# A change to a kernel

A Trainium2 kernel in Tile. Each change is traced through the code before it is run; then its result is given, and at the end why.

## The inputs

From the reference program:

~~~python
D_MODEL = 1024
BATCH = 1
SEQ = 256
DEPTH = 1
D_CONV = D_MODEL
CONV_WIDTH = 3
N_HEADS = 16
HEAD_DIM = 64
D_ATTN = N_HEADS * HEAD_DIM
ATTN_PATTERNS = ((128, 1), (512, 4), (2048, 16))
QB = 128
IN_COLS = 4 * D_CONV + 4 * D_ATTN + 2 * D_MODEL
EPS = 1e-6
DEPTH_2 = 2
N_MEM = 256
MAIN_W = 3 * D_MODEL // 4
N_HEADS_2 = MAIN_W // HEAD_DIM
MEM_HEADS = 4
MEM_W = D_MODEL - MAIN_W
MEM_HEAD_DIM = MEM_W // MEM_HEADS
MIX_W = MAIN_W + MEM_W
NSA_KV_HEADS = 1
NSA_KV_W = NSA_KV_HEADS * HEAD_DIM
CMP_LEN = 32
CMP_STRIDE = 16
CMP_HIDDEN = 4 * HEAD_DIM
SLC_BLOCK = 64
SLC_TOPK = 16
WINDOW = 512
NSA_Q_CHUNK = 64
FORCE_SCORE = 1.0e4
MOBA_BLOCK = 256
MOBA_TOPK = 3
MOBA_Q_CHUNK = 8
REL_BUCKETS = 32
REL_MAX_DIST = 128
D_FF = 2816
CONV_W = 3
N_A = DEPTH_2 // 2
N_B = DEPTH_2 - N_A
ALPHA = (2.0 * DEPTH_2) ** 0.25
BETA = (8.0 * DEPTH_2) ** -0.25
LN_EPS = 1e-5
NEG_INF = -1e30
TINY = 1e-30
A_IN = sum(A_IN_SIZES)
B_IN_SIZES = (MAIN_W, MEM_W)
B_IN = sum(B_IN_SIZES)
def setup_inputs(seed=0):
    out = dict(first_inputs(seed))
    for name, value in second_inputs(seed + 1).items():
        if name != "x":
            out[name + "_2"] = value
    return out
def setup_inputs(seed=0):
    import zlib
    import numpy as np
    out = dict(_drawn_inputs(seed))
    spreads = {}
    factors = {'norm_g': 3.77,
     'b_merge': 8.0,
     'final_g': 2.834,
     'a_cmp_pe_k_2': 8.0,
     'a_cmp_w1_k_2': 3.04,
     'a_cmp_w2_k_2': 3.168,
     'a_cmp_pe_v_2': 5.93,
     'a_w_mem_kv_2': 2.859,
     'b_w_mem_kv_2': 2.878,
     'ffn_conv_b_2': 8.0}
    for name, (base, spread) in spreads.items():
        noise = np.random.default_rng([zlib.crc32(name.encode()), seed]).standard_normal(out[name].shape)
        drawn = base * np.exp(spread * noise) if base else spread * noise
        out[name] = jnp.asarray(drawn.astype(out[name].dtype))
    for name, factor in factors.items():
        out[name] = (out[name] * factor).astype(out[name].dtype)
    return out
~~~

## The kernel

This version passes the check below. Parts that the changes do not touch are left out, as marked.

~~~python
import math
from contextlib import ExitStack, nullcontext
import numpy as np
import concourse.bass as bass
import concourse.tile as tile
from concourse import mybir
from concourse._compat import with_exitstack
F32 = mybir.dt.float32
F32R = mybir.dt.float32r
AF = mybir.ActivationFunctionType
OP = mybir.AluOpType
AX = mybir.AxisListType
S = 256
D = 1024
KD = D // 128
H1 = 16
H2 = 12
DFF = 2816
MF = DFF // 128
NCMP = 15
ALPHA = 4.0 ** 0.25
LN_EPS = 1e-5
RMS_EPS = 1e-6
NEG = -1e30
TINY = 1e-30
BIG = 3e38
GELU_C = math.sqrt(2.0 / math.pi)
KO = {"o": [0, 1, 2, 3, 4, 5, 6, 7], "a": [6, 7, 0, 1, 2, 3, 4, 5], "b": [6, 7, 0, 1, 2, 3, 4, 5]}
OUT_ORDER = [(0, 0), (2, 0), (0, 1), (2, 1), (1, 0), (1, 1), (3, 0), (3, 1)]
TOK_FIRST = (False, True)
def ffn_order(l):
    tok = TOK_FIRST[l]
    o = [("fx", 0), ("fx", 1)] if tok else []
    for m in range(MF):
        o += [("fa", m)] if m > 1 or not tok else []
        o += [("fb", m)]
        if 1 <= m < MF - 2:
            o.append(("fo", m - 1))
    return o + [("fo", m) for m in range(MF - 3, MF)]
# ... lines 40 to 67 left out
def pack(inp):
    def colw(w, c0, n=128):
        return w[:, c0:c0 + n].reshape(KD, 128, n).transpose(1, 0, 2)
    def colx(w, c0, i, ko=None):
        ko = list(range(8)) if ko is None else ko
        a = w[:, c0:c0 + 256].reshape(KD, 128, 256)
        return a[ko[4 * i:4 * i + 4]].transpose(1, 0, 2)
# ... lines 75 to 142 left out
def alibi_tiles():
    p = np.arange(128)[:, None]
    j = np.arange(256)[None, :]
    dl = 128 + p - j
    c = ((dl >= 0) & (dl <= 128)).astype(np.float64) + ((dl >= 0) & (dl % 4 == 0)) \
        + ((dl >= 0) & (dl % 16 == 0))
    slopes = np.exp2(-8.0 * np.arange(1, H1 + 1) / H1)
    out = np.empty((128, H1, 256), np.float32)
    for h in range(H1):
        b = -slopes[h] * dl + np.log(np.maximum(c, 1.0))
        out[:, h] = np.where(c > 0, b, NEG)
    return out
def bucket_onehot():
    n = np.arange(256)
    nf = np.maximum(n, 1).astype(np.float32)
    large = 16 + (np.log(nf / np.float32(16)) / np.float32(math.log(128 / 16))
                  * np.float32(16)).astype(np.int32)
    bk = np.where(n < 16, n, np.minimum(large, 31))
    oh = np.zeros((33, 384), np.float32)
    for i in range(384):
        d = 255 - i
        oh[bk[d] if d >= 0 else 32, i] = 1.0
    return oh
def feat_vecs(inp):
    g = {k: np.asarray(v) for k, v in inp.items()}
    def fm(a):
        a = a.reshape(-1, a.shape[-1] // 128, 128)
        return a.transpose(2, 1, 0).reshape(128, -1)
# ... lines 171 to 179 left out
FV_N = 504
def select_mat():
    m = np.zeros((128, 32), np.float32)
    for p in range(128):
        m[p, p % 32] = 1.0
    return m
@with_exitstack
def tile_net(ctx, tc, wpack, x, gvec, normg, fvec, alibi, onehot, relb, sel, out):
    nc = tc.nc
    PE, DVE, ACT, POOL, SP = nc.tensor, nc.vector, nc.scalar, nc.gpsimd, nc.sync
    UNITS = plan()
    RB, HB, LA = 5, 6, 9
    PRI = 600
    LOW = 64
    NWARM = 12
    const = ctx.enter_context(tc.tile_pool(name="const", bufs=1))
    wp = ctx.enter_context(tc.tile_pool(name="wp", bufs=1))
    big = ctx.enter_context(tc.tile_pool(name="big", bufs=1))
    wk = ctx.enter_context(tc.tile_pool(name="wk", bufs=3))
    ps = ctx.enter_context(tc.tile_pool(name="ps", bufs=2, space=bass.MemoryType.PSUM))
    scratch = nc.dram_tensor("rel_rows", (H2, 128, 384), F32, kind="Internal").ap()
    raw, hl = {}, {}
    st = {"dma": 0, "prep": 0, "ptr": 0, "hold": []}
    def issue_after(ins):
        return tc.issue_after(ins.ins) if ins is not None else nullcontext()
    def is_raw(i):
        return UNITS[i][0] in ("w1k", "w1v")
    def dma_to(n):
        while st["dma"] <= min(n, len(UNITS) - 1):
            i = st["dma"]
            raw[i] = wp.tile([128, 1024], F32, name="raw", tag="raw", bufs=RB)
            SP.dma_start(raw[i], wpack[i])
            st["dma"] += 1
    def at(*name):
        return UNITS.index(name)
# ... lines 215 to 219 left out
    def pair(i):
        for k in free:
            if free[k] and any(a <= i < b for a, b in spans.get(k, [(0, len(UNITS))])):
                free[k] -= 1
                kind[i] = k
                if k == "w":
                    return [wp.tile([128, 1024], F32R, name=n, tag=n, bufs=HB) for n in ("whi", "wlo")]
                t = big.tile([128, 2, 1024], F32R, name="w" + k[:2], tag=k[:2], bufs=2)
                return [t[:, 0, :], t[:, 1, :]]
# ... lines 229 to 247 left out
    def take(*name):
        i = st["ptr"]
        assert UNITS[i] == name, (UNITS[i], name)
        st["ptr"] += 1
        prep_to(i + LA)
        if is_raw(i):
            return i, raw[i]
        return i, hl[i]
    def drop(i):
        if is_raw(i):
            del raw[i]
            dma_to(i + RB)
        else:
            del hl[i]
            free[kind.pop(i)] += 1
    def view(w, kind):
        if kind == "W":
            return w.rearrange("p (k c) -> p k c", k=8)
        if kind == "X":
            return w.rearrange("p (k c) -> p k c", k=4)
        return w
    def mm_w(out_ps, w, X):
        hi, lo = view(w[0], "W"), view(w[1], "W")
        xh, xl = X
        n = 0
        for k in range(8):
            PE.matmul(out_ps, hi[:, k], xh[k], start=(k == 0), stop=False)
            PE.matmul(out_ps, lo[:, k], xh[k], start=False, stop=False)
        for k in range(8):
            PE.matmul(out_ps, hi[:, k], xl[k], start=False, stop=(k == 7))
    def mm_x(out_ps, w, X, ks, tb, start, stop):
        hi, lo = view(w[0], "X"), view(w[1], "X")
        xh, xl = X
        t = slice(128 * tb, 128 * tb + 128)
        for n, k in enumerate(ks):
            PE.matmul(out_ps, xh[k][:, t], hi[:, n], start=(start and n == 0), stop=False)
            PE.matmul(out_ps, xh[k][:, t], lo[:, n], start=False, stop=False)
        for n, k in enumerate(ks):
            PE.matmul(out_ps, xl[k][:, t], hi[:, n], start=False, stop=(stop and n == len(ks) - 1))
    def bank(tag, shape=(128, 512)):
        return ps.tile(list(shape), F32, name=tag, tag=tag, bufs=2)
    def tmp(tag, bufs=2, dt=F32, n=256):
        return wk.tile([128, n], dt, name=tag, tag=tag, bufs=bufs)
    ident = const.tile([128, 128], F32, name="ident")
# ... lines 292 to 294 left out
    fv = const.tile([128, FV_N], F32, name="fv")
    selm = const.tile([128, 32], F32, name="selm")
    ohs = wk.tile([128, 512], F32, name="P", tag="P", bufs=4)[0:33, 0:384]
    rls = const.tile([33, H2], F32, name="rls")
    mhalf = const.tile([128, 1], F32, name="mhalf")
    POOL.memset(mhalf, -0.5)
    xt = big.tile([128, 2, D], F32, name="xt")
    gb = None
    def load_gb(rows, late=False):
        t = big.tile([128, 2, D], F32, name="gb", tag="gb")
        if late:
            behind(t[:, 0, 0:1])
        for i, r in enumerate(rows):
            POOL.dma_start(t[:, i, :], bass.AP(tensor=gvec.tensor, offset=gvec.offset + r * D,
                                               ap=[[0, 128], [1, D]]))
        return t
    XT = (big.tile([128, KD, S], F32R, name="xth"), big.tile([128, KD, S], F32R, name="xtl"))
    SA = [big.tile([128, KD, S], F32R, name=n, tag="sa", bufs=2) for n in ("sah", "sal")]
    def ksl(t):
        return [t[:, k, :] for k in range(KD)]
    Xk = (ksl(XT[0]), ksl(XT[1]))
    Ak = (ksl(SA[0]), ksl(SA[1]))
    def stat(name, n=1):
        return wk.tile([128, n], F32, name=name, tag=name, bufs=4)
    bst = {}
    def chunk_stats(tb, q, h, n=1):
        if q == 0:
            bst[tb] = stat("bst", 24)
        for i in range(q, q + n):
            DVE.bn_stats(bst[tb][:, 6 * i:6 * i + 6], h[:, 256 * i:256 * i + 256])
    def rstd_of(tb, rms, eps):
        mv = stat("mv", 2)
        DVE.bn_aggr(mv, bst[tb].rearrange("p (a b) -> p a b", a=4))
        v = stat("var")
        if rms:
            DVE.scalar_tensor_tensor(v, mv[:, 0:1], mv[:, 0:1], mv[:, 1:2], op0=OP.mult, op1=OP.add)
            DVE.tensor_scalar(v, v, eps, None, op0=OP.add)
        else:
            DVE.tensor_scalar(v, mv[:, 1:2], eps, None, op0=OP.add)
        r = stat("rstd")
        pw = POOL.tensor_tensor(r, v, mhalf, OP.pow)
        return mv, r, pw
    def split_out(dst, k, src):
        ACT.activation(dst[0][:, k, :], src, AF.Copy)
        DVE.tensor_tensor(dst[1][:, k, :], src, dst[0][:, k, :].bitcast(F32), OP.subtract)
    for tb in range(2):
        for c in (slice(0, 512), slice(512, 1024)):
            SP.dma_start(xt[:, tb, c], x[128 * tb:128 * tb + 128, c])
    dma_to(RB - 1)
    ng = const.tile([128, KD], F32, name="ng")
# ... lines 345 to 347 left out
    def fill_mem(l, what):
        ids, X = [], ([], [])
        def part(i):
            n, w = take("mem", i)
            ids.append(n)
            for j in range(2):
                wv = view(w[j], "X")
                X[j].extend(wv[:, k] for k in range(4))
        part(0)
        if "k" in what:
            t = big.tile([128, 2, 256], F32, name="kmT", tag="kmT")
            kmT[l] = t
            for m in range(2):
                p = bank("mm")[:, 0:256]
                n, w = take("km%d" % l, m)
                hi, lo = view(w[0], "W"), view(w[1], "W")
                for h in range(2):
# ... lines 365 to 367 left out
                    for k in ks:
                        PE.matmul(p, hi[:, k], X[0][k], start=(k == 0), stop=False)
                        PE.matmul(p, lo[:, k], X[0][k], start=False, stop=False)
                    for k in ks:
                        PE.matmul(p, hi[:, k], X[1][k], start=False, stop=(k == 7))
                drop(n)
                ACT.activation(t[:, m, :], p, AF.Copy)
        if "v" in what:
            t = big.tile([128, 2, 256], F32, name="vmt", tag="vmt")
            vmt[l] = t
            p = [bank("mm")[:, 0:256] for _ in range(2)]
            for i in range(2):
                n, w = take("vm%d" % l, i)
                for tb in range(2):
                    mm_x(p[tb], w, X, range(4 * i, 4 * i + 4), tb, i == 0, i == 1)
                drop(n)
                if i == 0 and "k" not in what:
                    part(1)
            for tb in range(2):
                ACT.activation(t[:, tb, :], p[tb], AF.Copy)
        for i in ids:
            drop(i)
    Tq = {}
    def load_T(kind, qd):
        t = big.tile([128, 4, 256], F32, name="Tq", tag="Tq", bufs=2)
        if kind == 1:
            behind(t[:, 0, 0:1])
            POOL.dma_start(t, alibi[:, 4 * qd:4 * qd + 4, :])
        else:
            for i in range(4):
                h = 4 * qd + i
                POOL.dma_start(t[:, i, :], bass.AP(tensor=scratch.tensor,
                                                   offset=scratch.offset + h * 128 * 384 + 127,
                                                   ap=[[383, 128], [1, 256]]))
        Tq[kind, qd] = t
    def causal_item(heads, brs, T, v_of, gate, pre_pv, done, room=None):
        nb = len(brs)
        e = {}
        def s1():
            e["nm"] = stat("nm", 4 * nb).rearrange("p (t h b) -> p t h b", t=2, h=2)
            e["sm"] = stat("sm", 4 * nb).rearrange("p (t h b) -> p t h b", t=2, h=2)
            for b in range(nb):
                p = [bank("s"), bank("s")]
                for t, (c0, c1, k1) in enumerate(((0, 128, 128), (128, 384, 256))):
                    for hi, (r, q, kk, ti) in enumerate(heads):
                        PE.matmul(p[hi][:, c0:c1], q[r, 128 * t:128 * t + 128], kk[b][r, 0:k1],
                                  start=True, stop=True)
                for hi, (r, q, kk, ti) in enumerate(heads):
                    P = room[hi, b] if room else wk.tile([128, 512], F32, name="P", tag="P", bufs=4)
                    e["P", hi, b] = P
                    for tb, (c0, c1, j0) in enumerate(((0, 128, 128), (128, 384, 0))):
                        DVE.tensor_tensor_reduce(out=P[:, c0:c1], in0=p[hi][:, c0:c1], in1=T[:, ti, j0:256],
                                                 scale=-1.0, scalar=BIG, op0=OP.add, op1=OP.min,
                                                 accum_out=e["nm"][:, tb, hi, b:b + 1])
                    for tb, (c0, c1) in enumerate(((0, 128), (128, 384))):
                        ACT.activation(P[:, c0:c1], P[:, c0:c1], AF.Exp, scale=-1.0,
                                       bias=e["nm"][:, tb, hi, b:b + 1],
                                       accum_out=e["sm"][:, tb, hi, b:b + 1])
        def mid():
            sm = e["sm"]
            DVE.reciprocal(sm, sm)
            if gate is not None:
                DVE.tensor_tensor(sm, sm, gate, OP.mult)
            for hi in range(2):
                for b in range(nb):
                    P = e["P", hi, b]
                    for tb, (c0, c1) in enumerate(((0, 128), (128, 384))):
                        DVE.tensor_scalar(P[:, c0:c1], P[:, c0:c1], sm[:, tb, hi, b:b + 1], None, op0=OP.mult)
        def s2():
            for hi in range(2):
                for b in range(nb):
                    P = e.pop(("P", hi, b))
                    p = bank("pt")
                    PE.transpose(p[:, 0:128], P[:, 0:128], ident)
                    PE.transpose(p[:, 128:256], P[:, 128:256], ident)
                    PE.transpose(p[:, 256:384], P[:, 256:384], ident)
                    PT = wk.tile([128, 512], F32, name="PT", tag="PT", bufs=4)
                    e["PT", hi, b] = PT
                    if nb == 2 and b == 1 and hi == 1:
                        DVE.tensor_copy(PT[:, 0:384], p[:, 0:384])
                    else:
                        ACT.activation(PT[:, 0:384], p[:, 0:384], AF.Copy)
        def s3():
            po = bank("o")
            first = True
            if pre_pv is not None:
                pre_pv(po)
                first = False
            for b in range(nb):
                for sb, (c0, c1, t0) in enumerate(((0, 256, 0), (256, 384, 128))):
                    for hi in range(2):
                        PE.matmul(po[64 * hi:64 * hi + 64, t0:256], v_of(b, hi, sb), e["PT", hi, b][:, c0:c1],
                                  start=(first and sb == 0 and b == 0), stop=(b == nb - 1 and sb == 1),
                                  skip_group_check=True)
            done(po)
        return [s1, mid, s2, s3]
    def mem_item(l, pr, qm, done):
        e = {}
        def s1():
            e["nm"] = stat("nmm", 4).rearrange("p (h t) -> p h t", h=2)
            e["sm"] = stat("smm", 4).rearrange("p (h t) -> p h t", h=2)
            p = [bank("s"), bank("s")]
            for tb in range(2):
                for hi in range(2):
                    r = slice(64 * hi, 64 * hi + 64)
                    PE.matmul(p[hi][:, 256 * tb:256 * tb + 256], qm[r, 128 * tb:128 * tb + 128], kmT[l][r, pr, :],
                              start=True, stop=True)
            for hi in range(2):
                DVE.tensor_reduce(e["nm"][:, hi, :], p[hi].rearrange("p (t m) -> p t m", t=2), axis=AX.X,
                                  op=OP.max, negate=True)
                P = wk.tile([128, 512], F32, name="P", tag="P", bufs=4)
                e["P", hi] = P
                for tb in range(2):
                    c = slice(256 * tb, 256 * tb + 256)
                    ACT.activation(P[:, c], p[hi][:, c], AF.Exp, bias=e["nm"][:, hi, tb:tb + 1],
                                   accum_out=e["sm"][:, hi, tb:tb + 1])
        def mid():
            DVE.reciprocal(e["sm"], e["sm"])
            for hi in range(2):
                P = e["P", hi]
                for tb in range(2):
                    c = slice(256 * tb, 256 * tb + 256)
                    DVE.tensor_scalar(P[:, c], P[:, c], e["sm"][:, hi, tb:tb + 1], None, op0=OP.mult)
        def s2():
            for hi in range(2):
                P = e.pop(("P", hi))
                p = bank("pt")
                for tb in range(2):
                    for mb in range(2):
                        PE.transpose(p[:, 256 * mb + 128 * tb:256 * mb + 128 * tb + 128],
                                     P[:, 256 * tb + 128 * mb:256 * tb + 128 * mb + 128], ident)
                PT = wk.tile([128, 512], F32, name="PT", tag="PT", bufs=4)
                e["PT", hi] = PT
                ACT.activation(PT, p, AF.Copy)
        def s3():
            po = bank("o")
            for mb in range(2):
                for hi in range(2):
                    PE.matmul(po[64 * hi:64 * hi + 64, 0:256],
                              vmt[l][:, mb, 128 * pr + 64 * hi:128 * pr + 64 * hi + 64],
                              e["PT", hi][:, 256 * mb:256 * mb + 256], start=(mb == 0), stop=(mb == 1),
                              skip_group_check=True)
            done(po)
        return [s1, mid, s2, s3]
    f8 = lambda name: big.tile([128, KD, S], F32, name=name, tag="f8", bufs=2)
    wm = bank("s")
    for _ in range(NWARM):
        PE.matmul(wm[:, 0:128], ident, ident, start=True, stop=True)
    dg = []
    chunk_stats(0, 0, xt[:, 0, :], 4)
    _, r0, _ = rstd_of(0, True, RMS_EPS)
    junk = f8("junk")
    sq = [stat("sq0"), stat("sq1")]
    for half in range(2):
        ACT.activation(junk[:, 2 * half:2 * half + 2, :].rearrange("p k t -> p (k t)"),
                       xt[:, 1, 512 * half:512 * half + 512], AF.Square,
                       accum_out=sq[half])
    DVE.tensor_scalar(sq[0], sq[0], 1.0 / D, RMS_EPS, op0=OP.mult, op1=OP.add)
    DVE.scalar_tensor_tensor(sq[0], sq[1], 1.0 / D, sq[0], op0=OP.mult, op1=OP.add)
    r1 = stat("rstd")
    POOL.tensor_tensor(r1, sq[0], mhalf, OP.pow)
    for r in (r0, r1):
        dg.append(wk.tile([128, 512], F32, name="P", tag="P", bufs=4)[:, 0:128])
# ... lines 531 to 537 left out
    for ks in ((0, 2, 1, 3), (4, 5, 6, 7)):
        for tb in range(2):
            for k in ks:
                PE.matmul(pf[k][:, 128 * tb:128 * tb + 128], xt[:, tb, 128 * k:128 * k + 128], dg[tb],
                          start=True, stop=True)
        for k in ks:
            xh = ACT.activation(XT[0][:, k, :], pf[k], AF.Copy, scale=ng[:, k:k + 1])
            xl = DVE.scalar_tensor_tensor(XT[1][:, k, :], pf[k], ng[:, k:k + 1], XT[0][:, k, :].bitcast(F32),
                                          op0=OP.mult, op1=OP.subtract)
    st["hold"] = [(xh, xl)] * 5
    def behind(t):
        DVE.tensor_copy(t, XT[1][0:t.shape[0], 7, 255:256].bitcast(F32))
# ... lines 550 to 557 left out
    v1 = big.tile([128, 2, D], F32, name="v1", tag="v")
    def proj_tok(name, c, dst_fn, first=False):
        i0, a = take(name, c, 0)
        i1, b = take(name, c, 1)
# ... lines 562 to 572 left out
        for tb in range(2):
# ... lines 574 to 586 left out
    rrow = const.tile([H2, 384], F32, name="rrow")
    ACT.activation(rrow, p33[0:H2, 0:384], AF.Copy)
    POOL.dma_start(scratch, rrow[:, None, :].to_broadcast([H2, 128, 384]))
    def feat(name, X):
        i, w = take(*name)
        p = bank("mm")
        mm_w(p[:, 0:256], w, X)
        drop(i)
        return p[:, 0:256]
# ... lines 596 to 600 left out
    def mk1(j):
        T = Tq[1, j // 2]
        heads = [(slice(64 * i, 64 * i + 64), qt[j], [kt[j]], 2 * (j % 2) + i) for i in range(2)]
        def done(po):
            ACT.activation(o1[:, j, :], po[:, 0:256], AF.Copy)
        it = causal_item(heads, [0], T,
# ... lines 607 to 610 left out
            def s1b():
                f()
                load_T(1, j // 2 + 2)
            it[0] = s1b
        return it
    class Seq:
        def __init__(self):
            self.q, self.c = [], []
        def add(self, it):
            self.q.append(it)
        def mid(self):
            if self.c and len(self.c) == 3:
                self.c.pop(0)()
        def post(self):
            if not self.c:
                if not self.q:
                    return
                self.c = list(self.q.pop(0))
            self.c.pop(0)()
        def busy(self):
            return bool(self.q or self.c)
    sq = Seq()
    def copy_scaled(name, src, scale):
        t = wk.tile([128, 256], F32, name=name, tag="qk", bufs=8)
        ACT.activation(t, src, AF.Copy, scale=scale)
        return t
# ... lines 637 to 646 left out
    def late():
        while att and (1, att[0] // 2) in Tq:
            sq.add(mk1(att.pop(0)))
    cw = fv[:, FV_CW:FV_CW + 24].rearrange("p (k w) -> p k w", w=3)
    def conv_taps(c, src, w0, w1):
        DVE.scalar_tensor_tensor(c[:, 1:256], src[:, 0:255], w1, c[:, 1:256], op0=OP.mult, op1=OP.add)
        DVE.scalar_tensor_tensor(c[:, 2:256], src[:, 0:254], w0, c[:, 2:256], op0=OP.mult, op1=OP.add)
# ... lines 654 to 666 left out
        ACT.activation(c, cx, AF.Copy, scale=cw[:, j, 2:3])
# ... lines 668 to 679 left out
    def silu_mul(name, j, other):
        p = feat((name, j), Xk)
        sg = tmp("t1")
        ACT.activation(sg, p, AF.Sigmoid)
        t = tmp("t2")
        DVE.tensor_tensor(t, sg, other[:, j, :], OP.mult)
        f = tmp("t3")
        DVE.tensor_tensor(f, t, p, OP.mult)
        split_out(SA, j, f)
# ... lines 689 to 700 left out
    for j in range(8):
        p = feat(("gc", j), Xk)
        sg = tmp("t1")
        ACT.activation(sg, p, AF.Sigmoid, bias=fv[:, FV_BM + j:FV_BM + j + 1])
# ... lines 705 to 707 left out
        ACT.activation(sg, p, AF.Sigmoid, bias=fv[:, FV_BM + 8 + j:FV_BM + 9 + j])
# ... lines 709 to 711 left out
        split_out(SA, j, t)
    def residual(tb, c0, acc, alpha):
        n = acc.shape[1]
        c = slice(c0, c0 + n)
        i = DVE.scalar_tensor_tensor(xt[:, tb, c], xt[:, tb, c], alpha, acc, op0=OP.mult, op1=OP.add)
        chunk_stats(tb, c0 // 256, xt[:, tb, :], n // 256)
        return i
    def final_norm(acc, *rest):
        def send(tb, c):
            (ACT, SP)[tb].dma_start(out[128 * tb:128 * tb + 128, c], xt[:, tb, c])
        halves = (slice(0, 512), slice(512, 1024))
        with tc.high_priority(offset=PRI):
            residual(0, 0, acc[0, 0], ALPHA)
            residual(0, 512, acc[0, 1], ALPHA)
            mv, r, _ = rstd_of(0, False, LN_EPS)
            nm = stat("nmr")
            rs = residual(1, 0, acc[1, 0], ALPHA)
            with issue_after(rs):
                DVE.scalar_tensor_tensor(nm, mv[:, 0:1], -1.0, r, op0=OP.mult, op1=OP.mult)
            c = halves[1]
            DVE.scalar_tensor_tensor(xt[:, 1, c], xt[:, 1, c], ALPHA, acc[1, 1], op0=OP.mult, op1=OP.add)
            for q, p in zip((2, 3), rest):
                c = slice(256 * q, 256 * q + 256)
                DVE.tensor_tensor(xt[:, 1, c], xt[:, 1, c], p[:, 0:256], OP.add)
                chunk_stats(1, q, xt[:, 1, :])
            mv, r1, pw = rstd_of(1, False, LN_EPS)
            for c in halves:
                DVE.scalar_tensor_tensor(xt[:, 1, c], xt[:, 1, c], mv[:, 0:1], gb[:, 0, c],
                                         op0=OP.subtract, op1=OP.mult)
            for c in halves:
                DVE.scalar_tensor_tensor(xt[:, 1, c], xt[:, 1, c], r1, gb[:, 1, c], op0=OP.mult, op1=OP.add)
                send(1, c)
            for i, c in enumerate(halves):
                y = xt[:, 0, c]
                ACT.activation(y, y, AF.Identity, bias=nm, scale=r)
                with issue_after(pw if i else None):
                    POOL.tensor_tensor(y, y, gb[:, 0, c], OP.mult)
                if i == 0:
                    POOL.tensor_tensor(y, y, gb[:, 1, c], OP.add)
                    send(0, c)
            for e, c in ((POOL, slice(512, 768)), (DVE, slice(768, 1024))):
                e.tensor_tensor(xt[:, 0, c], xt[:, 0, c], gb[:, 1, c], OP.add)
            send(0, halves[1])
    def norm_all(acc, alpha, rms, eps):
        def apply(tb, mv, r, q, aside):
            c = slice(256 * q, 256 * q + 256)
            y, g0, g1 = xt[:, tb, c], gb[:, 0, c], gb[:, 1, c]
            if aside:
                nm = 0.0
                if not rms:
                    nm = stat("nmr")
                    DVE.scalar_tensor_tensor(nm, mv[:, 0:1], -1.0, r, op0=OP.mult, op1=OP.mult)
                ACT.activation(y, y, AF.Copy if rms else AF.Identity, bias=nm, scale=r)
                POOL.tensor_tensor(y, y, g0, OP.mult)
                if not rms:
                    DVE.tensor_tensor(y, y, g1, OP.add)
            elif rms:
                DVE.scalar_tensor_tensor(y, y, r, g0, op0=OP.mult, op1=OP.mult)
            else:
                DVE.scalar_tensor_tensor(y, y, mv[:, 0:1], g0, op0=OP.subtract, op1=OP.mult)
                DVE.scalar_tensor_tensor(y, y, r, g1, op0=OP.mult, op1=OP.add)
        def to_feat(tb, q):
            p = bank("o")
            for i in range(2):
                k = 2 * q + i
                PE.transpose(p[:, 128 * i:128 * i + 128], xt[:, tb, 128 * k:128 * k + 128], ident)
            pv = p[:, 0:256].rearrange("p (k t) -> p k t", k=2)
            t = slice(128 * tb, 128 * tb + 128)
            xh = ACT.activation(XT[0][:, 2 * q:2 * q + 2, t], pv, AF.Copy)
            xl = DVE.tensor_tensor(XT[1][:, 2 * q:2 * q + 2, t], pv, XT[0][:, 2 * q:2 * q + 2, t].bitcast(F32),
                                   OP.subtract)
            st["xt"] = xh, xl
        def put(tb, mv, r, qs, aside, feats):
            for q in qs:
                apply(tb, mv, r, q, q in aside)
            for q in qs:
                if q in feats:
                    to_feat(tb, q)
        with tc.high_priority(offset=PRI):
            for c0, p in acc[0]:
                residual(0, c0, p, alpha)
            mv, r, _ = rstd_of(0, rms, eps)
            residual(1, *acc[1][0], alpha)
            put(0, mv, r, (0, 1, 2, 3), (2, 3), (0, 1))
            for c0, p in acc[1][1:]:
                residual(1, c0, p, alpha)
        for q in (2, 3):
            to_feat(0, q)
# ... lines 800 to 802 left out
    def out_gemm(name, key, X, alpha, rms, eps, filler, hooks=()):
        ko = KO[key]
        hooks = list(hooks)
        half0 = [bank("mm") for _ in range(2)]
        c2 = [bank("s") for _ in range(2)]
        c3 = [None, None]
        def reg(tb, c):
            if c < 2:
                return half0[tb][:, 256 * c:256 * c + 256]
            if c == 3 and c3[tb] is None:
                c3[tb] = bank("pt")
            return (c2 if c == 2 else c3)[tb][:, 0:256]
        for c, i in OUT_ORDER[:4]:
            n, w = take(name, c, i)
            for tb in range(2):
                mm_x(reg(tb, c), w, X, ko[4 * i:4 * i + 4], tb, i == 0, i == 1)
            drop(n)
            if hooks:
                hooks.pop(0)()
        un = [take(name, c, i) for c, i in OUT_ORDER[4:]]
        def tail(c, tb):
            for i in range(2):
                mm_x(reg(tb, c), un[(c // 2) * 2 + i][1], X, ko[4 * i:4 * i + 4], tb, i == 0, i == 1)
        tail(1, 0)
        tail(3, 0)
        tail(1, 1)
        tail(3, 1)
        for n, _ in un:
            drop(n)
        norm_all([[(0, half0[tb]), (512, c2[tb][:, 0:256]), (768, c3[tb][:, 0:256])] for tb in range(2)],
                 alpha, rms, eps)
        free_now, held = {"wo": (0, 4), "wa": (2, 4), "wb": (0, 7)}[name]
        st["hold"] = [(None, None)] * free_now + [st["xt"]] * held
        if filler:
            filler()
    gb = load_gb([0], True)
    out_gemm("wo", "o", Ak, 1.0, True, RMS_EPS, lambda: fill_mem(0, "kv"))
    gb = load_gb([1, 2])
    for qd in range(2):
        load_T(2, qd)
    kc2 = big.tile([128, 2, 256], F32, name="kc2")
    ksw = big.tile([128, 2, 256], F32, name="ksw")
    blk = big.tile([128, 2, 16, 32], F32, name="blk", tag="f8", bufs=2)
    kcbd = const.tile([128, 64], F32, name="kcbd")
    vcb = const.tile([128, 2, 128], F32, name="vcb")
    POOL.memset(blk, 0.0)
    POOL.memset(kc2[64:128, :, 255:256], 0.0)
    POOL.memset(kcbd, 0.0)
    POOL.memset(vcb, 0.0)
    p = feat(("kcvc",), Xk)
    for i in range(2):
        r = slice(64 * i, 64 * i + 64)
        ACT.activation(kc2[0:64, i, :], p[r, :], AF.Copy)
        DVE.tensor_copy(kc2[64:128, i, 0:255], p[r, 1:256])
    for i in range(2):
        pe = fv[:, FV_PE + 16 * i:FV_PE + 16 * i + 16]
        kv = kc2[:, i, :].rearrange("p (n r) -> p n r", r=16)
        for a in range(2):
            DVE.tensor_tensor(blk[:, i, 8 * a:8 * a + 8, 0:NCMP],
                              kv[:, a:a + NCMP, 0:16:2].rearrange("p n j -> p j n"),
                              pe[:, 8 * a:8 * a + 8, None].to_broadcast([128, 8, NCMP]), OP.add)
    p = feat(("kskw",), Xk)
    for i in range(2):
        r = slice(64 * i, 64 * i + 64)
        ACT.activation(ksw[0:64, i, :], p[r, :], AF.Copy)
        DVE.tensor_copy(ksw[64:128, i, :], p[r, :])
    cps = {}
    def compress_part(i, part):
        nm = "w1k" if i == 0 else "w1v"
        if part == 0:
            cps[i] = bank("o")
        for u in (2 * part, 2 * part + 1):
            n, w = take(nm, u)
            wv = view(w, "X")
            for c in range(4):
                PE.matmul(cps[i][32 * c:32 * c + 32, 0:256], blk[:, i, 4 * u + c, :], wv[:, c],
                          start=(u == 0), stop=(u == 3), skip_group_check=True,
                          tile_position=(0, 32 * c))
            drop(n)
    hs = {}
    def compress_h(i):
        hs[i] = tmp("hs")
        ACT.activation(hs[i], cps[i][:, 0:256], AF.Copy)
    ht = {}
    def compress_g(i):
        q = bank("pt")
        for m in range(2):
            PE.matmul(q[:, 32 * m:32 * m + 32], hs[i][:, 128 * m:128 * m + 128], selm, start=True, stop=True)
        u = q[:, 0:64]
        a = tmp("cg1", n=64)
        ACT.activation(a, u, AF.Square)
        DVE.tensor_scalar(a, a, 0.044715, 1.0, op0=OP.mult, op1=OP.add)
        DVE.tensor_tensor(a, a, u, OP.mult)
        ACT.activation(a, a, AF.Tanh, scale=GELU_C)
        b = tmp("cg2", n=64)
        DVE.scalar_tensor_tensor(b, a, 1.0, u, op0=OP.add, op1=OP.mult)
        DVE.tensor_scalar(b, b, 0.5, None, op0=OP.mult)
        ht[i] = b.rearrange("p (m n) -> p m n", m=2)
    def compress_o(i):
        w2 = fv[:, FV_W2 + 128 * i:FV_W2 + 128 * i + 128].rearrange("p (m d) -> p m d", m=2)
        q = bank("pt")
        if i == 0:
            for m in range(2):
                PE.matmul(q[0:64, 0:32], w2[:, m, :], ht[i][:, m, :], start=(m == 0), stop=(m == 1))
            ACT.activation(kcbd[0:64, 0:NCMP], q[0:64, 0:NCMP], AF.Copy)
            DVE.tensor_copy(kcbd[64:128, 32:32 + NCMP], q[0:64, 0:NCMP])
        else:
            for m in range(2):
                PE.matmul(q[0:32, 0:64], ht[i][:, m, :], w2[:, m, :], start=(m == 0), stop=(m == 1))
            for n in range(4):
                f = ACT.activation if n % 2 == 0 else None
                d = vcb[32 * n:32 * n + NCMP, n // 2, 64 * (n % 2):64 * (n % 2) + 64]
                if f:
                    ACT.activation(d, q[0:NCMP, 0:64], AF.Copy)
                else:
                    DVE.tensor_copy(d, q[0:NCMP, 0:64])
    va = big.tile([128, 2, 128], F32, name="va", tag="va")
    G = const.tile([128, 2, 36], F32, name="G")
    Gv = G.rearrange("p t (h b) -> p t h b", b=3)
    qa = {}
    def q_tile(name, j, d, key):
        p = feat((name, j), Xk)
        sq2_mid()
        d[key] = wk.tile([128, 256], F32, name="qa", tag="qk", bufs=8)
        ACT.activation(d[key], p, AF.Copy, scale=0.125)
    PTc = {}
    def cmp_item(qd):
        e = {}
        T = Tq[2, qd]
        def s1():
            bc = wk.tile([128, 2, 4, 32], F32, name="bc", tag="bc", bufs=1)
            POOL.memset(bc, NEG)
            POOL.tensor_copy(bc[:, 0, :, 0:7], T[:, :, 159:256:16])
            POOL.tensor_copy(bc[:, 1, :, 0:NCMP], T[:, :, 31:256:16])
            p = bank("s")
            for tb in range(2):
                for i in range(2):
                    PE.matmul(p[:, 128 * tb + 64 * i:128 * tb + 64 * i + 64],
                              qa[2 * qd + i][:, 128 * tb:128 * tb + 128], kcbd, start=True, stop=True)
            P = wk.tile([128, 512], F32, name="P", tag="P", bufs=4)
            e["P"] = P
            Pv = P[:, 0:256].rearrange("p (g n) -> p g n", n=32)
            DVE.tensor_tensor(Pv, p[:, 0:256].rearrange("p (g n) -> p g n", n=32),
                              bc.rearrange("p t h n -> p (t h) n"), OP.add)
            m = stat("cm", 8)
            DVE.tensor_reduce(m, Pv, axis=AX.X, op=OP.max)
            DVE.tensor_scalar(m, m, 0.5 * NEG, None, op0=OP.max)
            DVE.tensor_tensor(Pv, Pv, m[:, :, None].to_broadcast([128, 8, 32]), OP.subtract)
            ACT.activation(P[:, 0:256], P[:, 0:256], AF.Exp)
        def mid():
            Pv = e["P"][:, 0:256].rearrange("p (g n) -> p g n", n=32)
            d = stat("cd", 8)
            DVE.tensor_reduce(d, Pv, axis=AX.X, op=OP.add)
            DVE.tensor_scalar(d, d, TINY, None, op0=OP.max)
            DVE.reciprocal(d, d)
            DVE.tensor_tensor(d.rearrange("p (t h) -> p t h", t=2), d.rearrange("p (t h) -> p t h", t=2),
                              Gv[:, :, 4 * qd:4 * qd + 4, 0], OP.mult)
            DVE.tensor_tensor(Pv, Pv, d[:, :, None].to_broadcast([128, 8, 32]), OP.mult)
        def s2():
            p = bank("pt")
            for tb in range(2):
                PE.transpose(p[:, 128 * tb:128 * tb + 128], e["P"][:, 128 * tb:128 * tb + 128], ident)
            PTc[qd] = wk.tile([128, 256], F32, name="PTc", tag="PTc", bufs=2)
            ACT.activation(PTc[qd], p[:, 0:256], AF.Copy)
        return [s1, mid, s2, lambda: None]
    pmore = big.tile([128, 4, 512], F32, name="pmore", tag="f8", bufs=2)
    def mkA(j):
        heads = [(slice(64 * i, 64 * i + 64), qa[j], [ksw[:, 0, :], ksw[:, 1, :]], 2 * (j % 2) + i)
                 for i in range(2)]
        def pre(po):
            PE.matmul(po[:, 0:256], vcb[:, j % 2, :], PTc[j // 2], start=True, stop=False,
                      skip_group_check=True)
        def done(po):
            split_out(SA, j, po[:, 0:256])
        return causal_item(heads, [0, 1], Tq[2, j // 2],
                           lambda b, hi, sb: va[:, sb, 64 * b:64 * b + 64],
                           Gv[:, :, 2 * j:2 * j + 2, 1:3], pre, done,
                           {(hi, b): pmore[:, 2 * hi + b, :] for hi in range(2) for b in range(2)} if j % 2 else None)
    class Pipe:
        def __init__(self):
            self.f = []
        def mid(self):
            for it in self.f:
                if len(it) == 3:
                    it.pop(0)()
        def post(self, new=None):
            for it in self.f:
                it.pop(0)()
            if new is not None:
                it = list(new)
                it.pop(0)()
                self.f.append(it)
            self.f = [it for it in self.f if it]
    pp = Pipe()
    def sq2_mid():
        pp.mid()
    q_tile("qma", 0, qa, 6)
    compress_part(0, 0)
    pp.post(mem_item(0, 0, qa[6], lambda po: split_out(SA, 6, po[:, 0:256])))
    q_tile("qma", 1, qa, 7)
    compress_part(0, 1)
    compress_h(0)
    pp.post(mem_item(0, 1, qa[7], lambda po: split_out(SA, 7, po[:, 0:256])))
    pp.mid()
    i0, a = take("vg", 0)
    i1, b = take("vg", 1)
    p = bank("mm")
    for tb in range(2):
        o = p[:, 256 * tb:256 * tb + 256]
        mm_x(o, a, Xk, [0, 1, 2, 3], tb, True, False)
        mm_x(o, b, Xk, [4, 5, 6, 7], tb, False, True)
    drop(i0)
    drop(i1)
    pv = p.rearrange("p (a b) -> p a b", a=2)
    ACT.activation(va, pv[:, :, 0:128], AF.Copy)
    ACT.activation(G, pv[:, :, 128:164], AF.Exp, scale=-1.0)
    DVE.tensor_scalar(G, G, 1.0, None, op0=OP.add)
    DVE.reciprocal(G, G)
    pp.post()
    compress_g(0)
    compress_part(1, 0)
    q_tile("qa", 0, qa, 0)
    pp.post()
    compress_part(1, 1)
    compress_h(1)
    compress_o(0)
    q_tile("qa", 1, qa, 1)
    compress_g(1)
    pp.post(cmp_item(0))
    q_tile("qa", 2, qa, 2)
    compress_o(1)
    pp.post(mkA(0))
    q_tile("qa", 3, qa, 3)
    pp.post(mkA(1))
    load_T(2, 2)
    q_tile("qa", 4, qa, 4)
    pp.post(cmp_item(1))
    pp.mid()
    pp.post(mkA(2))
    q_tile("qa", 5, qa, 5)
    pp.post(mkA(3))
    pp.mid()
# ... lines 1045 to 1052 left out
    pp.post()
    out_gemm("wa", "a", Ak, ALPHA, False, LN_EPS, lambda: fill_mem(1, "k"))
    def ffn(l, filler, last):
        b0 = FV_F + 88 * l
# ... lines 1057 to 1059 left out
        for tb in range(2):
            for half in range(2):
                acc[tb, half] = bank("s" if tb == 0 else "pt")
        gg = {}
        def first_two():
            us = [take("fx%d" % l, i) for i in range(2)]
            y = wk.tile([128, 512], F32, name="P", tag="P", bufs=4)
            po = [bank("mm") for _ in range(2)]
            for tb in range(2):
                for i in range(2):
                    mm_x(po[tb][:, 0:256], us[i][1], Xk, range(4 * i, 4 * i + 4), tb, i == 0, i == 1)
                ACT.activation(y[:, 256 * tb:256 * tb + 256], po[tb][:, 0:256], AF.Copy)
            for i, _ in us:
                drop(i)
            return y
        def ab(m):
            if m < 2 and TOK_FIRST[l]:
                p = bank("o")
                for tb in range(2):
                    PE.transpose(p[:, 128 * tb:128 * tb + 128],
                                 y[:, 256 * tb + 128 * m:256 * tb + 128 * m + 128], ident)
            else:
                p = bank("mm")
                i, w = take("fa%d" % l, m)
                mm_w(p[:, 0:256], w, Xk)
                drop(i)
            c = tmp("t1")
            ACT.activation(c, p[:, 0:256], AF.Identity, bias=cbf[:, m:m + 1], scale=cwf[:, m, 2:3])
            conv_taps(c, p[:, 0:256], cwf[:, m, 0:1], cwf[:, m, 1:2])
            i, w = take("fb%d" % l, m)
            pb = bank("mm" if m < 2 and TOK_FIRST[l] else "o")[:, 0:256]
            mm_w(pb, w, Xk)
            drop(i)
            ge = tmp("t2")
            ACT.activation(ge, c, AF.Gelu_apprx_tanh)
            f = tmp("t3")
            DVE.tensor_tensor(f, ge, pb, OP.mult)
            gh = wk.tile([128, 256], F32R, name="gh", tag="gh", bufs=3)
            gl = wk.tile([128, 256], F32R, name="gl", tag="gl", bufs=3)
            ACT.activation(gh, f, AF.Copy)
            DVE.tensor_tensor(gl, f, gh.bitcast(F32), OP.subtract)
            gg[m] = (gh, gl)
        def od(w, m, tb, c0, dst, start, stop):
            hi, lo = w
            t = slice(128 * tb, 128 * tb + 128)
            gh, gl = gg[m]
            c = slice(c0, c0 + dst.shape[1])
            PE.matmul(dst, gh[:, t], hi[:, c], start=start, stop=False)
            PE.matmul(dst, gh[:, t], lo[:, c], start=False, stop=False)
            PE.matmul(dst, gl[:, t], hi[:, c], start=False, stop=stop)
# ... lines 1110 to 1126 left out
        for tb, c0, dst, fr in ends:
# ... lines 1128 to 1142 left out
    TB = {0: Tq[2, 0]}
    load_T(2, 1)
    TB[1] = Tq[2, 1]
    SA = [big.tile([128, KD, S], F32R, name=n, tag="sa", bufs=2) for n in ("sah", "sal")]
    Ak = (ksl(SA[0]), ksl(SA[1]))
    vb = big.tile([128, 2, 768], F32, name="vb", tag="v")
# ... lines 1149 to 1154 left out
    def mkB(j):
        heads = [(slice(64 * i, 64 * i + 64), qt[j], [kt[j]], 2 * (j % 2) + i) for i in range(2)]
        return causal_item(heads, [0], TB[j // 2],
                           lambda b, hi, sb: vb[:, sb, 128 * j + 64 * hi:128 * j + 64 * hi + 64],
                           None, None, lambda po: split_out(SA, j, po[:, 0:256]))
# ... lines 1160 to 1179 left out
    def hk():
        pp.mid()
        pp.post()
# ... lines 1183 to 1186 left out
def kernel(**inputs):
# ... lines 1188 to 1205 left out
    args = [nc.dram_tensor(k, a.shape, mybir.dt.from_np(a.dtype), kind="ExternalInput").ap()
            for k, a in arrays.items()]
    o = nc.dram_tensor("out", (S, D), F32, kind="ExternalOutput").ap()
# ... lines 1209 to 1213 left out
~~~

## The check

Each version is built for the chip and then run in the instruction-level simulator with its race detector on. The run must end, and the outputs must be finite and agree with the reference within bounds. A version can fail by a data race, a semaphore race, a deadlock, NaN or inf, wrong values, a read of memory that it has not written, or a refusal by the build. The simulator fills memory that was never written with NaN and refuses most reads of bytes that still belong to an earlier tile. Tile gives a tile its slot at its first write; tiles of one tag take their slots in the order in which the code first writes them, while other ready work may be reordered; a deadlock over slots is found when the kernel is built.

## Change 1, to the kernel above

~~~diff
--- before.py
+++ after.py
@@ -400,29 +400,46 @@
                                                    offset=scratch.offset + h * 128 * 384 + 127,
                                                    ap=[[383, 128], [1, 256]]))
         Tq[kind, qd] = t
-    def causal_item(heads, brs, T, v_of, gate, pre_pv, done, room=None):
+    def scores_plain(heads, nb):
+        for b in range(nb):
+            p = [bank("s"), bank("s")]
+            for t, (c0, c1, k1) in enumerate(((0, 128, 128), (128, 384, 256))):
+                for hi, (r, q, kk, ti) in enumerate(heads):
+                    PE.matmul(p[hi][:, c0:c1], q[r, 128 * t:128 * t + 128], kk[b][r, 0:k1],
+                              start=True, stop=True)
+            for hi in range(2):
+                yield hi, b, 0, p[hi][:, 0:128]
+                yield hi, b, 1, p[hi][:, 128:384]
+    def scores_split(heads, nb):
+        def mm(dst, r, q, t, n):
+            PE.matmul(dst, q[:, 128 * t:128 * t + 128], ksh[:, :, 0:n], start=True, stop=False)
+            PE.matmul(dst, q[:, 128 * t:128 * t + 128], kwl[:, :, 0:n], start=False, stop=True)
+        p = bank("s")
+        for hi, (r, q, kk, ti) in enumerate(heads):
+            mm(p[:, 256 * hi:256 * hi + 256], r, q, 0, 128)
+        for hi in range(2):
+            for b in range(2):
+                yield hi, b, 0, p[:, 256 * hi + 128 * b:256 * hi + 128 * b + 128]
+        for hi, (r, q, kk, ti) in enumerate(heads):
+            p = bank("s")
+            mm(p, r, q, 1, 256)
+            for b in range(2):
+                yield hi, b, 1, p[:, 256 * b:256 * b + 256]
+    def causal_item(heads, brs, T, v_of, gate, pre_pv, done, room=None, scores=scores_plain):
         nb = len(brs)
         e = {}
         def s1():
             e["nm"] = stat("nm", 4 * nb).rearrange("p (t h b) -> p t h b", t=2, h=2)
             e["sm"] = stat("sm", 4 * nb).rearrange("p (t h b) -> p t h b", t=2, h=2)
-            for b in range(nb):
-                p = [bank("s"), bank("s")]
-                for t, (c0, c1, k1) in enumerate(((0, 128, 128), (128, 384, 256))):
-                    for hi, (r, q, kk, ti) in enumerate(heads):
-                        PE.matmul(p[hi][:, c0:c1], q[r, 128 * t:128 * t + 128], kk[b][r, 0:k1],
-                                  start=True, stop=True)
-                for hi, (r, q, kk, ti) in enumerate(heads):
-                    P = room[hi, b] if room else wk.tile([128, 512], F32, name="P", tag="P", bufs=4)
-                    e["P", hi, b] = P
-                    for tb, (c0, c1, j0) in enumerate(((0, 128, 128), (128, 384, 0))):
-                        DVE.tensor_tensor_reduce(out=P[:, c0:c1], in0=p[hi][:, c0:c1], in1=T[:, ti, j0:256],
-                                                 scale=-1.0, scalar=BIG, op0=OP.add, op1=OP.min,
-                                                 accum_out=e["nm"][:, tb, hi, b:b + 1])
-                    for tb, (c0, c1) in enumerate(((0, 128), (128, 384))):
-                        ACT.activation(P[:, c0:c1], P[:, c0:c1], AF.Exp, scale=-1.0,
-                                       bias=e["nm"][:, tb, hi, b:b + 1],
-                                       accum_out=e["sm"][:, tb, hi, b:b + 1])
+            for hi, b, tb, src in scores(heads, nb):
+                if tb == 0:
+                    e["P", hi, b] = room[hi, b] if room else wk.tile([128, 512], F32, name="P", tag="P", bufs=4)
+                c0, c1, j0 = ((0, 128, 128), (128, 384, 0))[tb]
+                P = e["P", hi, b][:, c0:c1]
+                nm = e["nm"][:, tb, hi, b:b + 1]
+                DVE.tensor_tensor_reduce(out=P, in0=src, in1=T[:, heads[hi][3], j0:256], scale=-1.0, scalar=BIG,
+                                         op0=OP.add, op1=OP.min, accum_out=nm)
+                ACT.activation(P, P, AF.Exp, scale=-1.0, bias=nm, accum_out=e["sm"][:, tb, hi, b:b + 1])
         def mid():
             sm = e["sm"]
             DVE.reciprocal(sm, sm)
@@ -841,7 +858,8 @@
     for qd in range(2):
         load_T(2, qd)
     kc2 = big.tile([128, 2, 256], F32, name="kc2")
-    ksw = big.tile([128, 2, 256], F32, name="ksw")
+    ksh = big.tile([128, 2, 256], F32R, name="ksh")
+    kwl = wk.tile([128, 2, 256], F32R, name="kwl", tag="kwl", bufs=1)
     blk = big.tile([128, 2, 16, 32], F32, name="blk", tag="f8", bufs=2)
     kcbd = const.tile([128, 64], F32, name="kcbd")
     vcb = const.tile([128, 2, 128], F32, name="vcb")
@@ -864,8 +882,10 @@
     p = feat(("kskw",), Xk)
     for i in range(2):
         r = slice(64 * i, 64 * i + 64)
-        ACT.activation(ksw[0:64, i, :], p[r, :], AF.Copy)
-        DVE.tensor_copy(ksw[64:128, i, :], p[r, :])
+        for o in (slice(0, 64), slice(64, 128)):
+            ACT.activation(ksh[o, i, :], p[r, :], AF.Copy)
+        for o in (slice(0, 64), slice(64, 128)):
+            DVE.tensor_tensor(kwl[o, i, :], p[r, :], ksh[r, i, :].bitcast(F32), OP.subtract)
     cps = {}
     def compress_part(i, part):
         nm = "w1k" if i == 0 else "w1v"
@@ -881,7 +901,7 @@
             drop(n)
     hs = {}
     def compress_h(i):
-        hs[i] = tmp("hs")
+        hs[i] = tmp("hs", 1)
         ACT.activation(hs[i], cps[i][:, 0:256], AF.Copy)
     ht = {}
     def compress_g(i):
@@ -919,12 +939,20 @@
     va = big.tile([128, 2, 128], F32, name="va", tag="va")
     G = const.tile([128, 2, 36], F32, name="G")
     Gv = G.rearrange("p t (h b) -> p t h b", b=3)
-    qa = {}
+    qa, qs = {}, {}
     def q_tile(name, j, d, key):
         p = feat((name, j), Xk)
         sq2_mid()
         d[key] = wk.tile([128, 256], F32, name="qa", tag="qk", bufs=8)
         ACT.activation(d[key], p, AF.Copy, scale=0.125)
+        if name == "qa":
+            for i in range(2):
+                r, o = slice(64 * i, 64 * i + 64), slice(64 - 64 * i, 128 - 64 * i)
+                t = "gh" if i == 0 else "gl"
+                qs[j, i] = wk.tile([128, 256], F32R, name="qs", tag=t, bufs=3)
+                ACT.activation(qs[j, i][r, :], p[r, :], AF.Copy, scale=0.125)
+                DVE.scalar_tensor_tensor(qs[j, i][o, :], p[r, :], 0.125, qs[j, i][r, :].bitcast(F32),
+                                         op0=OP.mult, op1=OP.subtract)
     PTc = {}
     def cmp_item(qd):
         e = {}
@@ -967,7 +995,7 @@
         return [s1, mid, s2, lambda: None]
     pmore = big.tile([128, 4, 512], F32, name="pmore", tag="f8", bufs=2)
     def mkA(j):
-        heads = [(slice(64 * i, 64 * i + 64), qa[j], [ksw[:, 0, :], ksw[:, 1, :]], 2 * (j % 2) + i)
+        heads = [(slice(64 * i, 64 * i + 64), qs[j, i], None, 2 * (j % 2) + i)
                  for i in range(2)]
         def pre(po):
             PE.matmul(po[:, 0:256], vcb[:, j % 2, :], PTc[j // 2], start=True, stop=False,
@@ -977,7 +1005,8 @@
         return causal_item(heads, [0, 1], Tq[2, j // 2],
                            lambda b, hi, sb: va[:, sb, 64 * b:64 * b + 64],
                            Gv[:, :, 2 * j:2 * j + 2, 1:3], pre, done,
-                           {(hi, b): pmore[:, 2 * hi + b, :] for hi in range(2) for b in range(2)} if j % 2 else None)
+                           {(hi, b): pmore[:, 2 * hi + b, :] for hi in range(2) for b in range(2)} if j % 2 else None,
+                           scores_split)
     class Pipe:
         def __init__(self):
             self.f = []
~~~

### Trace

1. The diff, hunk by hunk.
- Hunk 1: the score matmuls move into the generators `scores_plain` (two "s" banks per branch) and the new `scores_split` (three "s" banks, F32R operands `q`, `ksh`, `kwl`). `s1` now issues reduce and Exp per yielded region.
- Hunk 2: `ksw` (F32, `big`) becomes `ksh` (F32R, same size). `kwl` is new (F32R, [128,2,256], `wk`, bufs=1).
- Hunk 3: `ksh` is written by ACT on both halves, `kwl` by DVE from `p[r]` and `ksh[r, i]`.
- Hunk 4: tag "hs" goes from 2 slots to 1.
- Hunk 5: `qs[j, i]` is new, on tags "gh"/"gl" (bufs=3), with one ACT and one DVE write each.
- Hunk 6: `mkA` takes `qs[j, i]` as q.
- Hunk 7: `mkA` passes `scores_split`.

2. Do the split scores equal q·k? For i=0, `r`=0:64 and `o`=64:128, so `qs[j,0]` holds qh on top and ql below. For i=1 it is the reverse. `ksh[:, b, :]` holds kh of branch b in both halves, and `kwl[:, b, :]` holds kl in both halves. A K=128 contraction gives qh·kh+ql·kh, and the second matmul adds qh·kl+ql·kl. The total is (qh+ql)(kh+kl), whichever half holds qh. The residual is `0.125*p[r] - qs[r]`, the same scale as the ACT copy. The arithmetic agrees with the old product.

3. Do the yielded regions match the moving operand? For t=0, `ksh[:, :, 0:128]` streams branch 0 then branch 1, 256 columns, into `p[:, 256*hi:256*hi+256]`. (hi=0,b=0) is 0:128, (0,1) is 128:256, (1,0) is 256:384, (1,1) is 384:512, exactly `256*hi+128*b`. For t=1, `ksh[:, :, 0:256]` is 512 columns into one whole bank, with b at `256*b`. The `in1` widths are `T[..., 128:256]` (128) and `T[..., 0:256]` (256), equal to the `src` widths. `heads[hi][3]` is the old `ti`.

4. Two groups share the t=0 bank: can the second start spoil the first? The Trainium skill, "PSUM — Partial Sum Buffer", states that a first matmul clears the written-bits of the whole bank but not the data, and that matmuls complete in program order. The hi=0 group ends with `stop=True` before the hi=1 `start=True`, and nothing adds to columns 0:256 afterwards. The data survives. All these matmuls use 128 rows, so no two row tiles write one bank. In `scores_plain` each head keeps its own bank `p[hi]`.

5. Who writes the new bytes before the first read? `ksh`: loops i in 0,1 and o in both halves cover all 128 partitions × 2 × 256. For i=1, `ksh[r, 1]` with r=64:128 is written by the second ACT copy, ahead of the DVE reads. `kwl` has the same cover. `qs[j,i]`: ACT writes `r`, DVE writes `o`, together 128 partitions. `mkA(j)` follows `q_tile("qa", j)` for j=0..3 in the printed order (qa 2 before mkA(0), qa 3 before mkA(1), qa 5 before mkA(3)). `mkA(4)` and `mkA(5)` are in left-out lines. `qa[j]` is still written for `cmp_item`.

6. Are the operands legal? Each new DVE instruction has one PSUM input (`p[r]`) and one SBUF input starting on the same partition `r`. So there is no pair of SBUF inputs in different quadrants, and no second PSUM input. Outputs start at partition 0 or 64 with 64 partitions. The outputs are F32R in SBUF, and both matmul operands are F32R. The matmul output is at most 512 fp32 columns. The t=0 moving pattern has three dims against a flat 256-column destination, and the element counts agree. Whether F32R restricts that form, the Trainium skill does not say. This stays a residual risk of refusal.

7. Can "gh"/"gl" with 3 slots deadlock? Writes in order: qs0, qs1, qs2 (three slots), then `pp.post(mkA(0))` runs `s1` at once and its matmuls are the last readers of qs0. `q_tile("qa",3)` needs qs0's slot, and mkA(0)'s matmuls come earlier in the code. They need "s" banks, whose previous users (`mem_item`, `cmp_item(0)`) are read by earlier DVE and ACT work. qs4 needs qs1's slot, and `mkA(1)` precedes it. qs5 needs qs2's slot, and `pp.post(mkA(2))` precedes `q_tile("qa", 5)`. Each release lies before the write that waits on it. The later FFN `gh`/`gl` have the same shape, dtype and bufs, and follow `out_gemm("wa")`, which needs every `mkA` finished.

8. Three "s" banks on two slots. The third bank (hi=1, t=1) waits for the four readers of the t=0 bank, all yielded before it. Those reduces first-write four P tiles: (0,0), (0,1), (1,0), (1,1). The old code also held four before `mid`, in the order (0,0), (1,0), (0,1), (1,1), with two "s" banks per branch.

9. Do those four P slots come free without mkA's third bank? For mkA(0): the other live P is `cmp_item(0)`'s. `pp.post(new)` first pops one stage of each old item. After `q_tile("qa",2)`'s `pp.mid()`, that stage is cmp's `s2`, whose transposes release its P before mkA(0)'s `s1`. mkA(1) and mkA(3) use `pmore`. For mkA(0)'s tiles: `mid` runs in `q_tile("qa",3)` and `s2` in `pp.post(mkA(1))`, so all four are released before `cmp_item(1)` takes one. `pp.mid()` and `pp.post(mkA(2))` then run cmp(1)'s `s2` ahead of mkA(2)'s `s1`. No cycle forms.

10. Is one "hs" slot enough? Order: `compress_h(0)` writes, `compress_g(0)` reads, then `compress_h(1)` writes, `compress_g(1)` reads. The reader of hs[0] precedes the second write, so the slot is free in time.

11. Space. `ksh` replaces `ksw` at 2048 bytes per partition. `kwl` adds 2048 and "hs" gives back 1024. `qs` reuses existing tags. Net growth is 1024 bytes per partition. The total cannot be formed, since parts of the allocation are left out. The borrowing of tags suggests a tight budget, so a refusal is possible but not shown.

12. The rewritten `s1` for plain callers. The old order was reduce, reduce, Exp, Exp per head. The new order is reduce then Exp per region. The P tile is made at tb=0, which every generator yields before tb=1 of the same (hi, b). Exp reads `nm` and P from the reduce on another engine, a dependency Tile tracks through those tiles. No explicit wait was removed, as the block held none. Only DVE reads the score banks. In hunks 3 and 5 both ACT and DVE read `p`, and Tile serializes two engines on one bank of a tensor. `mk1` is partly left out and builds `heads` in the same four-field form.

13. Weighing. No wrong index, unwritten read, race or slot cycle was found. What remains possible is a refusal, over 1024 more bytes or the three-dim F32R operand, and neither follows from the printed lines. The riskiest new access is the write of `qs[3, i]` into qs0's slot, closed by `pp.post(mkA(0))` standing before `q_tile("qa", 3, qa, 3)`. The version should pass.

Verdict before the run: it passes the check (chance of passing: 77 in 100).

### Result

The version passed the check.

## Why change 1 passed

A near version failed with a data race:

~~~text
PsumBankConflict: PSUM bank conflict (core 0): PE WRITE(s_5022) and the earlier PE WRITE(s_5022) both use PSUM bank 1, partitions 0-31, and nothing orders them: the earlier instruction is PE instruction #3041 and engine PE is only synchronized with PE instructions through #3009. PSUM collision: two Tensor Engine matmuls from different row tiles (stationary operands at SBUF partitions 0 and 64, tiling mode 64x128) write the same PSUM bank quadrant (partitions 0-127 and 0-127) without ordering. The PE array runs different row tiles of one tiling mode concurrently; on trn2 this is NRT error 1004 (PSUM_COLLISION) at 4 or more fp32 columns per matmul and silently wrong sums at 1-2 columns.
[cut]
~~~

From that version to this one:

~~~diff
--- before.py
+++ after.py
@@ -414,5 +414,5 @@
         def mm(dst, r, q, t, n):
             PE.matmul(dst, q[:, 128 * t:128 * t + 128], ksh[:, :, 0:n], start=True, stop=False)
-            PE.matmul(dst, q[r, 128 * t:128 * t + 128], kwl[r, :, 0:n], start=False, stop=True)
+            PE.matmul(dst, q[:, 128 * t:128 * t + 128], kwl[:, :, 0:n], start=False, stop=True)
         p = bank("s")
         for hi, (r, q, kk, ti) in enumerate(heads):
~~~

The weakest place is the t=0 score bank in `scores_split`, where both heads write one "s" bank through `p[:, 256 * hi:256 * hi + 256]`. It holds because both matmuls in `mm` contract over all 128 partitions: `q[:, ...]` against `ksh[:, :, 0:n]` and `kwl[:, :, 0:n]`. No row tiling arises.

The near version used `q[r, ...]` and `kwl[r, :, 0:n]` in the second matmul. With `r` = 0:64 for hi=0 and 64:128 for hi=1, these are two 64-row tiles. The message names that case: stationary operands at partitions 0 and 64, tiling mode 64x128, one tile `s_5022`, PE #3041 not ordered. The message gives no source lines, but the two versions differ in that one line, and the t=0 bank is the only one the two heads share in `scores_split`, so the pair is the second matmuls of hi=0 and hi=1 at t=0.

The rule comes from the message and from the Trainium skill, "PSUM — Partial Sum Buffer": different row tiles must not write one bank at the same time, and software has to keep them apart. Message and page agree. `scores_plain` also uses 64-row operands, and is protected by one bank per head, `p[hi]`. The full-row form needs `kwl` written on both halves, which the loop over `o` does. This version was not run on a chip.

The trace in hindsight. Step 4 decided it: "All these matmuls use 128 rows, so no two row tiles write one bank", together with the separate `p[hi]` banks of `scores_plain`. The simulator pass settles, for the build, the doubts of step 6 (three-dim F32R moving operand) and step 11 (1024 more bytes per partition: 2048 for `kwl` less 1024 for "hs"). Steps 5, 7 and 9 traced `mkA(0)` to `mkA(3)` only; the later items, and part of `mk1` in step 12, lie in left-out lines. Step 13 named the qs slot reuse as riskiest; the near version shows the shared t=0 bank as the place that broke.

To carry over. When a change puts the outputs of several matmuls into one PSUM bank, check the partition range of each stationary operand: 64-row operands starting at 0 and at 64 are different row tiles and, in one tiling mode, must not write the same quadrant of that bank unordered.
